# A change to a kernel

A Trainium2 kernel in raw Bass. Each change is traced through the code before it is run; then its result is given, and at the end why.

## The inputs

From the reference program:

~~~python
D_MODEL = 1024
BATCH = 1
SEQ = 256
DEPTH = 2
GRID_W = 64
CTX_LEN = 256
D_MIX = D_MODEL
HEAD_DIM = 64
CONV_CH = D_MIX // 4
CONV_K = 3
ATT_HEADS = D_MIX // 2 // HEAD_DIM
ATT_KV_HEADS = 2
ATT_GROUP = ATT_HEADS // ATT_KV_HEADS
WINDOW = 128
BLOCK = 128
GLA_HEADS = D_MIX // 4 // HEAD_DIM
GLA_DK = HEAD_DIM
GLA_DV = HEAD_DIM
GLA_RANK = 16
GLA_NORMALIZER = 16.0
GLA_CHUNK = 32
D_FF = ((8 * D_MODEL + 3 * 256 - 1) // (3 * 256)) * 256
N_MOD = 6
ROPE_BASE = 10000.0
EPS = 1e-6
COL_SIZES = (CONV_CH, CONV_CH, CONV_CH,
             ATT_HEADS * HEAD_DIM, ATT_KV_HEADS * HEAD_DIM, ATT_KV_HEADS * HEAD_DIM,
             GLA_HEADS * GLA_DK, GLA_HEADS * GLA_DK, GLA_HEADS * GLA_DV, GLA_HEADS * GLA_DV,
             2 * GLA_RANK)
N_IN = sum(COL_SIZES)
COL_SPLITS = tuple(int(v) for v in np.cumsum(COL_SIZES)[:-1])
N_MEM = 256
MLSTM_HEADS = 4
MLSTM_HEAD_DIM = D_MODEL // 16
MLSTM_WIDTH = MLSTM_HEADS * MLSTM_HEAD_DIM
MLSTM_CHUNK = 64
MLSTM_CONV = 4
def setup_inputs(seed=0):
    out = dict(first_inputs(seed))
    for name, value in second_inputs(seed + 1).items():
        if name != "x":
            out[name + "_2"] = value
    return out
def setup_inputs(seed=0):
    import zlib
    import numpy as np
    out = dict(_drawn_inputs(seed))
    spreads = {}
    factors = {'attn_sink': 3.886,
     'gla_norm_g': 3.989,
     'mlstm_b_i_2': 51.435,
     'conf_ln_b_2': 3.094,
     'norm_xattn_w_2': 3.54,
     'norm_final_w_2': 8.481,
     'mlstm_norm_w_2': 3.621}
    for name, (base, spread) in spreads.items():
        noise = np.random.default_rng([zlib.crc32(name.encode()), seed]).standard_normal(out[name].shape)
        drawn = base * np.exp(spread * noise) if base else spread * noise
        out[name] = __import__('jax').numpy.asarray(drawn.astype(out[name].dtype))
    for name, factor in factors.items():
        out[name] = (out[name] * factor).astype(out[name].dtype)
    return out
~~~

## The kernel

This version passes the check below. Parts that the changes do not touch are left out, as marked.

~~~python
from contextlib import ExitStack
import numpy as np
import concourse.bass as bass
from concourse import mybir
F32 = mybir.dt.float32
F32R = mybir.dt.float32r
U8 = mybir.dt.uint8
ALU = mybir.AluOpType
ACT = mybir.ActivationFunctionType
AX = mybir.AxisListType
P = 128
D = 1024
# ... lines 13 to 19 stand in the diff
FT = FF // P
HD = 64
N_EXP = 8
PIECE = 2048
SLOTS = 6
SPLITS = 3
AHEAD = 2
FFN_PIECES = FT + 2 * FT // 4
MOD_PIECES = 6 * D // 256
# ... lines 29 to 34 left out
    for layer in range(DEPTH):
# ... lines 36 to 38 left out
    for layer in range(DEPTH):
# ... lines 40 to 43 left out
        at[name, 0] = (n, n + width)
        n += width
    return at, n
VEC, N_VEC = vector_columns()
# ... lines 48 to 54 stand in the diff
def build(nc, A, y_out):
    with ExitStack() as ctx:
        place = {"at": -(-nc.sbuf_base // 32) * 32}
        def sb(name, shape, dt=F32, over=None):
            n = int(np.prod(shape[1:])) * (1 if dt == U8 else 4)
            at = place[over] if over else place["at"]
            if not over:
                place[name] = at
                place["at"] += -(-n // 32) * 32
            return nc.alloc_sbuf_tensor_at(name, shape, dt, offset=at)
        xT = sb("xT", [P, KT, 2 * T])
        hT = sb("hT", [P, KT, 2 * T])
        h_lo = sb("h_lo", [P, KT, 2 * T], F32R, over="hT")
        mixT = sb("mixT", [P, KT, 2 * T])
        mix_lo = sb("mix_lo", [P, KT, 2 * T], F32R, over="mixT")
        a_hi = sb("a_hi", [P, KT, 2 * T], F32R)
        Z = sb("Z", [P, FT * 2 * T])
        Zr = sb("Zr", [P, FT * 2 * T], F32R, over="Z")
        tok = sb("tok", [P, 4 * 384])
        ring = sb("ring", [P, SLOTS, PIECE])
        ring_lo = sb("ring_lo", [P, SLOTS, PIECE], F32R, over="ring")
        ring_hi = sb("ring_hi", [P, SPLITS, PIECE], F32R)
        cst = sb("cst", [P, N_CONST])
        vec = sb("vec", [P, N_VEC])
        lvl_mask = sb("lvl_mask", [P, 2 * LEVELS, P], U8)
        gate_w = sb("gate_w", [17, DEPTH, 2, 256])
# ... lines 81 to 86 stand in the diff
        Zt = Z[:, :].rearrange("p (f n) -> p f n", n=2 * T)
        hflat = hT[:, :, :].rearrange("p a b -> p (a b)")
        mixflat = mixT[:, :, :].rearrange("p a b -> p (a b)")
        def const(name, lo=0, hi=None):
            a, b = CONST[name]
            return cst[:, a + lo:(b if hi is None else a + hi)]
        def v(name, layer=0, lo=0, hi=None):
# ... lines 94 to 96 left out
        def sem(name):
            if name not in sems:
                sems[name] = ctx.enter_context(nc.semaphore(name))
            return sems[name]
        def await_next(e, name, n=1):
            k = seen[e.engine, name] = seen.get((e.engine, name), 0) + n
            e.wait_ge(sem(name), k)
# ... lines 104 to 107 left out
        def link(e, ins):
            name = f"own_{str(e.engine).split('.')[-1]}"
            ins.then_inc(sem(name), 1)
            await_next(e, name)
        def phase_end(e):
            me = {nc.tensor.engine: "pe", nc.scalar.engine: "act", nc.vector.engine: "dve"}[e.engine]
            e.drain().then_inc(sem(f"phase_{me}"), 1)
            for other in ("pe", "act", "dve"):
                if other != me:
                    await_next(e, f"phase_{other}")
        n_pieces = A["stream"].shape[0]
        stream = {"n": 0, "release": False}
        splits = {}
        LOOP = 2 * FFN_PIECES
        def piece_slot(pe, it=0):
            n = stream["n"]
            stream["n"] += 1
            pe.wait_ge(sem("piece_split"), n + 1 + it * LOOP)
            return ring_hi[:, n % SPLITS, :], ring_lo[:, n % SLOTS, :]
        def split_ahead(e, who, more=1, it=0):
            more += 0 if who in splits else AHEAD
            for n in range(splits.get(who, 0), splits.get(who, 0) + more):
                raw, hi, lo = ring[:, n % SLOTS, :], ring_hi[:, n % SPLITS, :], ring_lo[:, n % SLOTS, :]
                if who == "act":
                    e.wait_ge(sem(f"piece_in_{n % SLOTS}"), 16 * (n // SLOTS + 1) + it * (16 * LOOP // SLOTS))
                    if n >= SPLITS:
                        e.wait_ge(sem("piece_used"), n - SPLITS + 1 + it * LOOP)
                    e.activation(hi, raw, ACT.Copy).then_inc(sem("piece_rounded"), 1)
                else:
                    e.wait_ge(sem("piece_rounded"), n + 1 + it * LOOP)
                    e.tensor_tensor(lo, raw, hi.bitcast(F32), ALU.subtract).then_inc(sem("piece_split"), 1)
            splits[who] = splits.get(who, 0) + more
        def mm(pe, *args, last_of=None, **kw):
            ins = pe.matmul(*args, **kw)
            if last_of:
                ins.then_inc(sem(last_of), 1)
            elif stream["release"]:
                ins.then_inc(sem("piece_used"), 1)
                stream["release"] = False
            return ins
        def whose(g, who):
            return who or ("act" if g % 2 == 0 else "dve")
        def pe_products(pe, groups, ready, who=None):
            counts = {"act": base(pe, "product_out_act"), "dve": base(pe, "product_out_dve")}
            ends = []
            for g, (terms, rows_, n, _, held) in enumerate(groups):
# ... lines 154 to 158 left out
                for k, (stationary, moving) in enumerate(terms):
                    if g == 0:
                        await_next(pe, ready)
                    for i, (w, a) in enumerate(((hi, 0), (hi, 1), (lo, 0))):
                        last = k == len(terms) - 1 and i == 2
                        mm(pe, bank[g % 4][:, 0:n], stationary(w, a), moving(w, a), start=k == 0 and i == 0, stop=last,
                           last_of=f"product_in_{whose(g, who)}" if last else None)
# ... lines 166 to 172 left out
        def take_products(e, me, groups, who=None):
            for g, (_, rows_, n, evs, held) in enumerate(groups):
# ... lines 175 to 179 left out
                for ev in evs:
                    if ev[0] == "copy":
                        _, out, scale, a, b = ev
# ... lines 183 to 189 left out
                    else:
                        _, x, gain, a, b = ev
                        ins = e.scalar_tensor_tensor(x, bank[g % 4][0:rows_, a:b], gain, x, ALU.mult, ALU.add)
                ins.then_inc(sem(f"product_out_{me}"), 1)
        def h(part, k, a, b):
            return (h_lo if part else a_hi)[:, k, a:b]
# ... lines 196 to 206 left out
        def token_major(outs, first=0, lo=0, n=256, held="new"):
# ... lines 208 to 215 left out
        def pe_norm(pe, n0, n1):
            for k in range(KT):
                await_next(pe, "squared")
                mm(pe, bank[0][:, n0:n1], const("mean"), hT[:, k, n0:n1], start=k == 0, stop=k == KT - 1,
                   last_of="mean_square" if k == KT - 1 else None)
        def act_norm(act, n0, n1, segments, split=True):
            for k in range(KT):
                act.activation(hT[:, k, n0:n1], xT[:, k, n0:n1], ACT.Square).then_inc(sem("squared"), 1)
# ... lines 224 to 227 left out
            for k in range(KT if split else 0):
# ... lines 229 to 234 left out
                act.activation(a_hi[:, k, n0:n1], hT[:, k, n0:n1], ACT.Copy).then_inc(sem("h_rounded"), 1)
        def dve_norm(dve, n0, n1, segments, split=True):
            def rest(k):
                await_next(dve, "h_rounded")
                dve.tensor_tensor(h_lo[:, k, n0:n1], hT[:, k, n0:n1], a_hi[:, k, n0:n1].bitcast(F32),
                                  ALU.subtract).then_inc(sem("h_split"), 1)
# ... lines 241 to 252 left out
        def act_split_mix(act, kts, n):
            for k in range(kts):
                act.activation(a_hi[:, k, 0:n], mixT[:, k, 0:n], ACT.Copy).then_inc(sem("mix_rounded"), 1)
        def dve_split_mix(dve, kts, n):
            for k in range(kts):
                await_next(dve, "mix_rounded")
                dve.tensor_tensor(mix_lo[:, k, 0:n], mixT[:, k, 0:n], a_hi[:, k, 0:n].bitcast(F32),
                                  ALU.subtract).then_inc(sem("mix_split"), 1)
        THREE = ((0, 0), (0, 1), (1, 0))
# ... lines 262 to 270 stand in the diff
                    for k in range(KT):
                        if first and f == 0 and half == 0:
                            await_next(pe, "h_split")
                        for i, (wp, ap) in enumerate(THREE):
                            last = k == KT - 1 and i == 2
                            mm(pe, bank[2 * (f % 2) + half][:, 0:T],
                               w[wp][:, k * 256 + half * P:k * 256 + (half + 1) * P],
                               h(ap, k, off, off + T), start=k == 0 and i == 0, stop=last,
                               last_of="up" if last and half else None)
                stream["release"] = True
# ... lines 281 to 287 stand in the diff
                    if f == 0 and half == 1:
                        pe.wait_ge(sem("down_added"), run * 8 + d + 1)
                    for i, (wp, ap) in enumerate(THREE):
                        last = f == FT - 1 and i == 2
                        mm(pe, bank[4 + d][:, 0:T], w[wp][:, (q % 4) * 512 + d * P:(q % 4) * 512 + (d + 1) * P],
# ... lines 293 to 302 stand in the diff
                    act.activation(mixT[:, f % 2, 0:T], bank[2 * (f % 2)][:, 0:T], ACT.Silu)\
                       .then_inc(sem("silu"), 1)
                if f >= 1:
# ... lines 306 to 316 stand in the diff
                if f >= 1:
                    dve.wait_ge(sem("hidden_rounded"), run * FT + f)
# ... lines 319 to 338 stand in the diff
            n = len(units)
            s_rd, p_rdy, pt_cp, o_cp = (base(pe, x) for x in ("scores_read", "probs", "probs_turned", "heads_out"))
            for i in range(n + 2):
                if i < n:
# ... lines 343 to 345 left out
                    for j, (l, r, m) in enumerate(u["scores"]):
                        last = j == len(u["scores"]) - 1
                        mm(pe, bank[(6 if u["apart"] else 0) + i % 2][:, 0:m], l, r, start=j == 0, stop=last,
                           last_of="scores" if last and not u["apart"] else None)
# ... lines 350 to 361 left out
                if i >= 2:
# ... lines 363 to 367 left out
                    for b, vt in enumerate(u["v"]):
                        last = b == len(u["v"]) - 1
# ... lines 370 to 373 left out
        def act_attention(act, units):
            n = len(units)
            nm, td, mx = (base(act, x) for x in ("neg_max", "turned", "mixed"))
            for i in range(n + 2):
                if i < n:
# ... lines 379 to 381 left out
                    if u["apart"]:
                        act.activation(sc[:, col + 3:col + 4], sc[:, col + 1:col + 2], ACT.Exp)
                        act.activation(S[i % 2][:, 0:u["nk"]], S[i % 2][:, 0:u["nk"]], ACT.Exp,
                                       bias=sc[:, col + 1:col + 2]).then_inc(sem("exps"), 1)
# ... lines 386 to 406 left out
        def dve_attention(dve, units):
            n = len(units)
            so, ex, td = (base(dve, x) for x in ("scores", "exps", "turned"))
            for i in range(n + 1):
# ... lines 411 to 426 left out
                if i >= 1:
# ... lines 428 to 443 left out
                    dve.tensor_scalar(Sj, Sj, sc[:, col + 5:col + 6], None, ALU.mult).then_inc(sem("probs"), 1)
# ... lines 445 to 479 left out
        def pe_mod(pe, layer):
            await_next(pe, "c_split")
            for p in range(MOD_PIECES + 1):
                if p < MOD_PIECES:
# ... lines 484 to 486 left out
                    for k in range(KT):
                        for part in range(2):
                            last = k == KT - 1 and part == 1
# ... lines 490 to 492 left out
                if p >= 1:
                    pe.wait_ge(sem("mod_rows"), base(pe, "mod_rows") + p)
                    for j in (2 * p - 2, 2 * p - 1):
                        last = j == 2 * MOD_PIECES - 1
                        mm(pe, bank[4][:, 2 * j:2 * j + 2], mod_rows[:, j * P:(j + 1) * P],
                           cst[0:4, CONST["pair"][0]:CONST["pair"][1]], start=True, stop=True,
                           last_of="modulation" if last else None)
            advance(pe, "mod_rows", MOD_PIECES)
            phase_end(pe)
        def act_mod(act, layer):
# ... lines 503 to 507 left out
            act.activation(c_mat[:, :, 0:2], c, ACT.Copy).then_inc(sem("c_rounded"), 1)
# ... lines 509 to 514 left out
        def dve_mod(dve, layer):
# ... lines 516 to 521 left out
            dve.tensor_tensor(c_mat[:, :, 2:4], v("c").rearrange("p (k s) -> p k s", s=2),
                              c_mat[:, :, 0:2].bitcast(F32), ALU.subtract).then_inc(sem("c_split"), 1)
# ... lines 524 to 540 left out
        def pe_rope(pe, layer):
            for j in range(5):
                if j >= 4:
                    await_next(pe, "rotated_read")
                mm(pe, bank[j % 4][:, 0:T], const("rot"), Zt[:, 6 + j, 0:T], start=True, stop=True,
                   last_of="rotated")
# ... lines 547 to 550 left out
        def dve_rope_conv(dve, layer):
            for j in range(5):
                await_next(dve, "rotated")
                z, t = Zt[:, 6 + j, 0:T], hT[:, j, 0:T]
                dve.tensor_tensor(t, bank[j % 4][:, 0:T], const("sin"), ALU.mult).then_inc(sem("rotated_read"), 1)
                link(dve, dve.tensor_tensor(z, z, const("cos"), ALU.mult))
# ... lines 557 to 605 left out
        def pe_gla_gates(pe, layer):
            for t in range(4):
                for d in range(2):
                    ps = bank[t][:, d * 256:(d + 1) * 256]
                    mm(pe, ps, lr_ones[0:17, d, t * P:(t + 1) * P], gate_w[:, layer, d, :], start=True, stop=True,
                       last_of="gates" if d == 1 else None)
# ... lines 612 to 628 left out
        def dve_gla_gates(dve, layer):
# ... lines 630 to 637 left out
            dve.scalar_tensor_tensor(g, Z[:, 0:2048], -1.0 / 16, g, ALU.mult, ALU.add).then_inc(sem("log_gates"), 1)
# ... lines 639 to 731 left out
        def pe_gla_out(pe, layer):
# ... lines 733 to 735 left out
            for d in range(2):
                for i, t in enumerate(ORDER[d]):
# ... lines 738 to 744 left out
                    elif i > 0:
                        await_next(pe, "state")
                        pe.nop().then_inc(sem("state_used"), 1)
# ... lines 748 to 763 left out
        def act_gla_out(act, layer):
# ... lines 765 to 770 left out
            for d in range(2):
                for i, t in enumerate(ORDER[d][:3]):
# ... lines 773 to 780 left out
                    act.activation(gKt, bank[4][:, 0:256], ACT.Copy).then_inc(sem("keys_copied"), 1)
            advance(act, "keys_decayed", 1)
            phase_end(act)
        def dve_gla_out(dve, layer):
# ... lines 785 to 791 left out
            for d in range(2):
                for i, t in enumerate(ORDER[d][:3]):
# ... lines 794 to 807 left out
                    dve.nop().then_inc(sem("state"), 1)
# ... lines 809 to 813 left out
        def pe_gla_norm(pe, layer):
            for c in range(2):
                await_next(pe, "gla_squared")
                n = 2 * T if layer == 0 else T
                mm(pe, bank[4 + c][:, 0:n], const("head_mean"), gSq[:, c, 0:n], start=True, stop=True,
                   last_of="gla_mean_square")
# ... lines 820 to 823 left out
        def act_gla_norm(act, layer):
# ... lines 825 to 834 left out
            for c in range(2):
                act.activation(gSi[:, c, 0:n], Zt[:, 15 + c, 0:n], ACT.Silu).then_inc(sem("gla_silu"), 1)
# ... lines 837 to 897 left out
        def dve_b2_conv(dve, layer):
# ... lines 899 to 904 left out
            dve.tensor_tensor(z, z, t, ALU.subtract).then_inc(sem("log_f"), 1)
# ... lines 906 to 933 left out
        def pe_b2_ln(pe, layer):
            for c in range(2):
                mm(pe, bank[0][:, 0:T], const("mean"), z2(6 + c), start=c == 0, stop=c == 1,
                   last_of="ln_mean" if c == 1 else None)
            for c in range(2):
                await_next(pe, "ln_squared")
                mm(pe, bank[1][:, 0:T], const("mean"), z2(8 + c), start=c == 0, stop=c == 1,
                   last_of="ln_var" if c == 1 else None)
# ... lines 942 to 966 left out
                dve.tensor_scalar(BH[:, j, 0:P], const("strict"), f[0], None, ALU.mult)
# ... lines 968 to 972 left out
                    dve.scalar_tensor_tensor(BH[:, j, 0:P], const("ident"), i[0], BH[:, j, 0:P], ALU.mult, ALU.add)
                    dve.scalar_tensor_tensor(BH[:, j, 256:384], const("ident"), i[1], BH[:, j, 256:384],
                                             ALU.mult, ALU.add)
# ... lines 976 to 1038 left out
        def x_units():
            return [dict(apart=None, scores=[(Zt[:, h, q * P:(q + 1) * P], z2(4 + h), T)], nk=T,
                         mask=const("masks", 128, 384), init=3 * NEG, sink=None,
                         v=[tok[:, t * 768 + h * P:t * 768 + (h + 1) * P] for t in range(2)], rows=(0, P),
                         out=mixT[:, h, q * P:(q + 1) * P]) for h in range(4) for q in range(TT)]
        LG = sc[:, 0:16].rearrange("p (t e) -> p t e", t=2)
        RK = sc[:, 16:32].rearrange("p (t e) -> p t e", t=2)
        EX = sc[:, 32:48].rearrange("p (t e) -> p t e", t=2)
# ... lines 1047 to 1053 stand in the diff
            for t in range(2):
                ins = dve.tensor_tensor(CMP[:, t], LG[:, t].unsqueeze(1).to_broadcast([P, N_EXP, N_EXP]),
                                        LG[:, t].unsqueeze(2).to_broadcast([P, N_EXP, N_EXP]), ALU.is_gt)
            dve.tensor_reduce(TOP[:, :, 0], LG[:, :, :], AX.X, ALU.max)
            link(dve, dve.tensor_copy(EX[:, :, :], LG[:, :, :]))
            link(dve, dve.tensor_reduce(RK[:, :, :], CMP[:, :, :, :], AX.X, ALU.add))
            for j in range(N_EXP - 1):
                m = N_EXP - 1 - j
                link(dve, dve.tensor_tensor(EQ[:, :, 0:m], LG[:, :, j + 1:N_EXP],
                                            LG[:, :, j:j + 1].to_broadcast([P, 2, m]), ALU.is_equal))
                link(dve, dve.tensor_tensor(RK[:, :, j + 1:N_EXP], RK[:, :, j + 1:N_EXP], EQ[:, :, 0:m], ALU.add))
# ... lines 1065 to 1094 stand in the diff
                stream["release"] = False
        X_ONLY = T
        b2_seg = lambda name, layer: [(0, T, (lambda k: v(name, layer, k, k + 1)), None)]
        mem_seg = lambda layer: b2_seg("norm_x", layer) + [(T, 2 * T, (lambda k: v("norm_mem", layer, k, k + 1)), None)]
        one = lambda q, s: 1.0
        def gate_gain(which):
            return lambda d, s: modT[:, 16 + 24 * which + d, s:s + 1]
        block = ctx.enter_context(nc.Block())
        @block.sync
        def _(sp):
            for name, dst in (("xT", xT[:, :, 0:T]), ("ctxT", xT[:, :, T:2 * T]), ("vectors", vec[:, :]),
                              ("constants", cst[:, :]), ("level_masks", Z[:, 0:2 * LEVELS * P]),
                              ("gate_w", gate_w[:, :, :, :])):
                sp.dma_start(dst, A[name]).then_inc(sem("vectors_in"), 16)
            def load(n, s):
                src = A["stream"][n] if isinstance(n, int) else A["stream"][bass.ds(n, 1)].rearrange("o p c -> (o p) c")
                sp.dma_start(ring[:, s, :], src).then_inc(sem(f"piece_in_{s}"), 16)
            for s in range(SLOTS):
                load(s, s)
            rounds = n_pieces // SLOTS
            with sp.Fori(1, rounds, 1) as r:
                for s in range(SLOTS):
                    sp.wait_ge(sem("piece_used"), (r - 1) * SLOTS + s + 1)
                    load(r * SLOTS + s, s)
# ... lines 1119 to 1124 stand in the diff
        @block.tensor
        def _(pe):
            for layer in range(DEPTH):
                n = 2 * T if layer == 0 else T
# ... lines 1129 to 1149 left out
            for layer in range(DEPTH):
# ... lines 1151 to 1173 left out
                if layer == 0:
                    pe_ffn(pe, 3, first=True)
                    phase_end(pe)
                else:
# ... lines 1178 to 1188 stand in the diff
        def _(act):
            for layer in range(DEPTH):
                n = 2 * T if layer == 0 else T
                act_mod(act, layer)
# ... lines 1193 to 1213 left out
            for layer in range(DEPTH):
# ... lines 1215 to 1239 left out
                if layer == 0:
                    act_ffn(act, 3)
                    phase_end(act)
                else:
# ... lines 1244 to 1252 stand in the diff
        def _(dve):
            for layer in range(DEPTH):
                n = 2 * T if layer == 0 else T
                dve_mod(dve, layer)
# ... lines 1257 to 1263 left out
                dve_gla_levels(dve, layer)
                dve_gla_out(dve, layer)
                dve_gla_norm(dve, layer)
                dve_split_mix(dve, KT, n)
# ... lines 1268 to 1276 stand in the diff
            dve.wait_ge(sem("mem_in"), 16)
            for k in range(KT):
                dve.tensor_copy(xT[:, k, 0:T], hT[:, k, 0:T])
            phase_end(dve)
            for layer in range(DEPTH):
# ... lines 1282 to 1301 left out
                phase_end(dve)
                dve_split_mix(dve, 4, T)
                take_products(dve, "dve", out_groups(4, T, one, 4), "dve")
# ... lines 1305 to 1320 stand in the diff
        @block.gpsimd
        def _(pool):
            for other in ("pe", "act", "dve"):
# ... lines 1324 to 1329 stand in the diff
    c = {}
    c["ident"] = np.eye(P)
    c["mean"] = np.full((P, P), 1.0 / D)
    c["head_mean"] = (r[:, None] // HD == r[None, :] // HD) / HD
    c["tri"] = r[:, None] <= r[None, :]
    c["tri_r"] = r[:, None] >= r[None, :]
# ... lines 1336 to 1341 stand in the diff
            rot[m + 16, m] = -1.0
        else:
            rot[m - 16, m] = 1.0
    c["rot"] = rot
    zero = np.zeros((P, P))
    after = np.where(r[None, :] >= r[:, None], 0.0, NEG)
# ... lines 1348 to 1351 left out
    pos = np.stack([t // 64, t % 64]).astype(np.float32)
# ... lines 1353 to 1369 left out
def ffn_pieces(gate, up, down):
    g = gate.reshape(KT, P, FT, P).transpose(2, 1, 0, 3)
    u = up.reshape(KT, P, FT, P).transpose(2, 1, 0, 3)
    d = down.reshape(FT, P, 2, 512).transpose(2, 0, 1, 3).reshape(2 * FT // 4, 4, P, 512).transpose(0, 2, 1, 3)
    return [np.concatenate([g, u], 3).reshape(FT, P, PIECE), d.reshape(-1, P, PIECE)]
# ... lines 1375 to 1380 left out
def kernel(**inputs):
# ... lines 1382 to 1384 left out
    pieces = []
# ... lines 1386 to 1391 left out
        for _ in range(2 if l == 0 else 1):
            pieces += ffn_pieces(i["w_up"][l][:, 0:FF], i["w_up"][l][:, FF:2 * FF], i["w_down"][l])
    for l in range(DEPTH):
        w = i["w_in_2"][l]
        w = np.concatenate([w[:, 0:1024], w[:, 1032:3080], w[:, 1024:1032], w[:, 3080:3088],
                            np.zeros((D, 240), np.float32)], 1)
        pieces += [by_columns(w), by_columns(i["w_out_2"][l]), by_columns(i["xattn_w_q_2"][l]),
                   by_columns(i["xattn_w_kv_2"][l]), by_columns(i["xattn_w_o_2"][l], 512)]
        if l == 0:
            pieces += ffn_pieces(i["ffn_w_gate_2"][0], i["ffn_w_up_2"][0], i["ffn_w_down_2"][0])
        else:
# ... lines 1403 to 1409 stand in the diff
        vec[:, a:b] = cols
    for l in range(DEPTH):
        put("b_mod", l, columns(i["b_mod"][l]))
# ... lines 1413 to 1438 left out
    arrays = dict(
        stream=np.concatenate(pieces, 0), xT=turned(i["x"][0]), ctxT=turned(i["ctx"][0]), memT=turned(i["mem_2"][0]),
        vectors=vec, constants=consts, level_masks=level_masks, gate_w=gate_w)
    nc = bacc.Bacc("TRN2", target_bir_lowering=False, num_devices=1)
    A = {}
    for name, a in arrays.items():
        A[name] = nc.dram_tensor(f"in_{name}", a.shape, mybir.dt.from_np(a.dtype), kind="ExternalInput").ap()
# ... lines 1446 to 1450 left out
~~~

## The check

Each version is built for the chip and then run in the instruction-level simulator with its race detector on. The run must end, and the outputs must be finite and agree with the reference within bounds. A version can fail by a data race, a semaphore race, a deadlock, NaN or inf, wrong values, a read of memory that it has not written, or a refusal by the build. The simulator fills memory that was never written with NaN and refuses most reads of bytes that still belong to an earlier tile. The race detector takes semaphore waits and drains, with what follows from them, as order. Queue order serves between TensorE's matmuls and transposes, except in the row-tile case below; on another engine it does not order a compute instruction's write after an earlier compute instruction's read, whatever the distance. It also counts as data races, when nothing orders them, two engines on one PSUM bank and 32-partition quadrant, reads included; two matmuls from different row tiles of one tiling mode into one bank and quadrant; and two Pool instructions in which different Q7 cores both read or both write the same 16 partitions, the cores being counted from each operand's start partition. A wait on an engine's compute instruction covers its earlier compute instructions. Most reads of SBUF or PSUM bytes last written under another tensor's name are refused, padding included.

## Change 1, to the kernel above

~~~diff
--- before.py
+++ after.py
@@ -13,7 +13,6 @@
 KT = D // P
 T = 256
 TT = T // P
-DENSE_RUNS = 4
 EPS = 1e-6
 DEPTH = 2
 FF = 2816
@@ -48,7 +47,7 @@
 CONST = {}
 N_CONST = 0
 for _name, _w in (("ident", P), ("mean", P), ("head_mean", P), ("tri", P), ("tri_r", P), ("ones", P),
-                  ("strict", P), ("rot", P), ("pair", 2), ("masks", 7 * P), ("cos", T), ("sin", T)):
+                  ("strict", P), ("rot", P), ("pair", 2), ("iota", P), ("masks", 7 * P), ("cos", T), ("sin", T)):
     CONST[_name] = (N_CONST, N_CONST + _w)
     N_CONST += _w
 LEVELS = 7
@@ -81,6 +80,7 @@
         modT = sb("modT", [P, 48, 2])
         a1 = sb("a1", [P, 2, KT, 2])
         sc = sb("sc", [P, 96])
+        overflow = sb("overflow", [P, 1], mybir.dt.int32)
         assert place["at"] <= nc.sbuf_usable_end
         psum = ctx.enter_context(nc.psum_tensor("psum", [P, 8, 512], F32))
         bank = [psum[:, i, :] for i in range(8)]
@@ -262,9 +262,9 @@
         def hid(f, part, of=None):
             at = f * 2 * T + part * T
             return (Zr if of is None else of)[:, at:at + T]
-        def pe_ffn(pe, run, off=0, it=0, first=False):
+        def pe_ffn(pe, run, off=0, first=False):
             for f in range(FT):
-                w = piece_slot(pe, it=it)
+                w = piece_slot(pe, )
                 if f >= 2:
                     pe.wait_ge(sem("hidden_full"), run * FT + f - 1)
                 for half in range(2):
@@ -281,7 +281,7 @@
             for q in range(2 * FT):
                 half, f = divmod(q, FT)
                 if q % 4 == 0:
-                    w = piece_slot(pe, it=it)
+                    w = piece_slot(pe, )
                 if half == 0:
                     pe.wait_ge(sem("hidden"), run * FT + f + 1)
                 for d in range(4):
@@ -293,10 +293,10 @@
                            hid(f, ap), start=f == 0 and i == 0, stop=last, last_of="down" if last else None)
                 if q % 4 == 3:
                     stream["release"] = True
-        def act_ffn(act, run, it=0):
+        def act_ffn(act, run):
             for f in range(FT + 1):
                 if f < FT:
-                    split_ahead(act, "act", it=it)
+                    split_ahead(act, "act")
                     act.wait_ge(sem("up"), run * FT + f + 1)
                     if f >= 2:
                         act.wait_ge(sem("hidden_full"), run * FT + f - 1)
@@ -306,11 +306,11 @@
                     act.wait_ge(sem("hidden_full"), run * FT + f)
                     act.activation(hid(f - 1, 0), hid(f - 1, 1, Z), ACT.Copy).then_inc(sem("hidden_rounded"), 1)
             for j in range(FT // 2):
-                split_ahead(act, "act", it=it)
-        def dve_ffn(dve, run, off=0, gains=None, expert=None, it=0):
+                split_ahead(act, "act")
+        def dve_ffn(dve, run, off, gains):
             for f in range(FT + 1):
                 if f < FT:
-                    split_ahead(dve, "dve", it=it)
+                    split_ahead(dve, "dve")
                     dve.wait_ge(sem("silu"), run * FT + f + 1)
                     dve.tensor_tensor(hid(f, 1, Z), mixT[:, f % 2, 0:T], bank[2 * (f % 2) + 1][:, 0:T], ALU.mult)\
                        .then_inc(sem("hidden_full"), 1)
@@ -319,20 +319,14 @@
                     dve.tensor_tensor(hid(f - 1, 1), hid(f - 1, 1, Z), hid(f - 1, 0).bitcast(F32), ALU.subtract)\
                        .then_inc(sem("hidden"), 1)
             for j in range(FT // 2):
-                split_ahead(dve, "dve", it=it)
+                split_ahead(dve, "dve")
                 if j not in (FT // 4, FT // 2 - 1):
                     continue
                 half = int(j > FT // 4)
                 for q in range(4 * half, 4 * half + 4):
                     dve.wait_ge(sem("down"), run * 8 + q + 1)
                     ps, x = bank[4 + q % 4][:, 0:T], xT[:, q, off:off + T]
-                    if expert is not None:
-                        dve.tensor_tensor(mixT[:, 2 + q % 2, 0:T], ps, expert, ALU.mult).then_inc(sem("gated"), 1)
-                        dve.wait_ge(sem("gated"), (run - DENSE_RUNS) * 8 + q + 1)
-                        dve.tensor_tensor(x, x, mixT[:, 2 + q % 2, 0:T], ALU.add).then_inc(sem("down_added"), 1)
-                    else:
-                        dve.scalar_tensor_tensor(x, ps, gains(q), x, ALU.mult, ALU.add)\
-                           .then_inc(sem("down_added"), 1)
+                    dve.scalar_tensor_tensor(x, ps, gains(q), x, ALU.mult, ALU.add).then_inc(sem("down_added"), 1)
         S = [hT[:, i, 0:512] for i in range(2)]
         PT = [hT[:, 2 + i, 0:512] for i in range(2)]
         def pe_attention(pe, units):
@@ -1047,7 +1041,18 @@
         TOP = sc[:, 48:50].rearrange("p (t e) -> p t e", t=2)
         CMP = mixT[:, 0, 0:128].rearrange("p (t i j) -> p t i j", t=2, i=N_EXP)
         EQ = mixT[:, 1, 0:16].rearrange("p (t e) -> p t e", t=2)
-        gates_all = mixT[:, 4:8, :].rearrange("p a b -> p (a b)")
+        POS = sc[:, 52:72].rearrange("p (t e) -> p t e", t=2)
+        GT = sc[:, 72:92].rearrange("p (t e) -> p t e", t=2)
+        h_tok = Z[:, 5632:7680].rearrange("p (t n) -> p t n", t=2)
+        y_e = Z[:, 7680:8704]
+        silu_b = [Z[:, 8704 + i * 256:8960 + i * 256] for i in range(2)]
+        hid_tok = [Z[:, 9216 + i * 256:9472 + i * 256] for i in range(2)]
+        place_w = [Z[:, 9728 + i * 256:9984 + i * 256] for i in range(2)]
+        select_w = Z[:, 10240:10496].rearrange("p (t n) -> p t n", t=2)
+        select = Z[:, 10496:10752].rearrange("p (t n) -> p t n", t=2)
+        g_part = [a_hi[:, 4 * i:4 * i + 2, :].rearrange("p a b -> p (a b)") for i in range(2)]
+        def hid_e(f, part):
+            return Zr[:, (2 * f + part) * P:(2 * f + part + 1) * P]
         def router_groups():
             return token_major([LG[:, t, :] for t in range(2)], n=N_EXP)
         def dve_router(dve):
@@ -1065,30 +1070,211 @@
             link(dve, dve.tensor_scalar(RK[:, :, :], RK[:, :, :], 1.5, None, ALU.is_lt))
             dve.tensor_tensor(EX[:, :, :], EX[:, :, :], TOP[:, :, :].to_broadcast([P, 2, N_EXP]), ALU.subtract)\
                .then_inc(sem("logits_below_max"), 1)
+            dve.drain().then_inc(sem("choices"), 1)
             await_next(dve, "logits_exp")
             link(dve, dve.tensor_tensor(EX[:, :, :], EX[:, :, :], RK[:, :, :], ALU.mult))
             link(dve, dve.tensor_reduce(TOP[:, :, 0], EX[:, :, :], AX.X, ALU.add))
             link(dve, dve.reciprocal(TOP[:, :, :], TOP[:, :, :]))
-            dve.tensor_tensor(LG[:, :, :], EX[:, :, :], TOP[:, :, :].to_broadcast([P, 2, N_EXP]), ALU.mult)\
-               .then_inc(sem("gates_ready"), 1)
-            for b in range(4):
-                await_next(dve, "gates_spread")
-                dve.tensor_copy(mixT[:, 4 + b, :], bank[b][:, :])
+            dve.memset(GT[:, :, :], 0.0)
+            link(dve, dve.memset(POS[:, :, :], -1.0))
+            dve.memset(y_e, 0.0)
+            dve.memset(place_w[1], 0.0)
+            dve.tensor_tensor(GT[:, :, 0:N_EXP], EX[:, :, :], TOP[:, :, :].to_broadcast([P, 2, N_EXP]), ALU.mult)
+            await_next(dve, "choice_counts")
+            for t in range(2):
+                ins = dve.tensor_tensor(POS[:, t, 0:N_EXP], RK[:, t, :], bank[t][:, 0:N_EXP], ALU.mult)
+            link(dve, ins)
+            link(dve, dve.tensor_scalar(POS[:, :, 0:N_EXP], POS[:, :, 0:N_EXP], -1.0, None, ALU.add))
+            link(dve, dve.tensor_reduce(TOP[:, 0, :], bank[2][:, 0:N_EXP], AX.X, ALU.max))
+            link(dve, dve.tensor_scalar(TOP[:, 0, :], TOP[:, 0, :], P + 0.5, None, ALU.is_gt))
+            dve.tensor_copy(overflow[:, :], TOP[:, 0, :])
+            for t in range(2):
+                for d in range(2):
+                    await_next(dve, "h_turned")
+                    dve.tensor_copy(h_tok[:, t, d * 512:(d + 1) * 512], bank[4 + 2 * t + d][:, :])
             phase_end(dve)
         def act_router(act):
             await_next(act, "logits_below_max")
             act.activation(EX[:, :, :], EX[:, :, :], ACT.Exp).then_inc(sem("logits_exp"), 1)
             phase_end(act)
         def pe_router(pe):
-            await_next(pe, "gates_ready")
+            for t in range(2):
+                for k in range(KT):
+                    out = bank[4 + 2 * t + k // 4][:, (k % 4) * P:(k % 4 + 1) * P]
+                    for part in range(2):
+                        mm(pe, out, h(part, k, t * P, (t + 1) * P).bitcast(F32), const("ident"), start=part == 0,
+                           stop=part == 1, last_of="h_turned" if part == 1 and k % 4 == 3 else None)
+            await_next(pe, "choices")
+            mm(pe, bank[0][:, 0:N_EXP], const("tri"), RK[:, 0, :], start=True, stop=True)
+            for b, last in ((1, "tri"), (2, "ones")):
+                mm(pe, bank[b][:, 0:N_EXP], const("ones"), RK[:, 0, :], start=True, stop=False)
+                mm(pe, bank[b][:, 0:N_EXP], const(last), RK[:, 1, :], start=False, stop=True,
+                   last_of="choice_counts" if b == 2 else None)
+            phase_end(pe)
+        PAIRS = FT // 2
+        def pe_scatter(pe, pre, s, i):
+            pe.wait_ge(sem(pre + "_y_copied"), s * 2 + 2)
             for b in range(4):
-                for e in (2 * b, 2 * b + 1):
-                    for t in range(2):
-                        last = e == 2 * b + 1 and t == 1
-                        mm(pe, bank[b][:, (e % 2) * T + t * P:(e % 2) * T + (t + 1) * P],
-                           LG[:, t, e:e + 1].to_broadcast([P, P]), const("ident"), start=True, stop=True,
-                           last_of="gates_spread" if last else None)
-            phase_end(pe)
+                if b >= 2:
+                    pe.wait_ge(sem(pre + "_x_added"), s * 4 + b - 1)
+                for c in range(2):
+                    d = 2 * b + c
+                    mm(pe, bank[6 + b % 2][:, c * T:(c + 1) * T], y_e[:, d * P:(d + 1) * P], place_w[1 - i],
+                       start=True, stop=True, last_of=pre + "_scattered" if c == 1 else None)
+        def dve_add_scattered(dve, pre, s):
+            for b in range(4):
+                dve.wait_ge(sem(pre + "_scattered"), s * 4 + b + 1)
+                x = xT[:, 2 * b:2 * b + 2, 0:T]
+                dve.tensor_tensor(x, x, bank[6 + b % 2].rearrange("p (c n) -> p c n", c=2), ALU.add)\
+                   .then_inc(sem(pre + "_x_added"), 1)
+        def pe_gather(pe, pre, r):
+            pe.wait_ge(sem(pre + "_selected"), r + 1)
+            for k in range(KT):
+                for t in range(2):
+                    mm(pe, bank[6 + k // 4][:, (k % 4) * P:(k % 4 + 1) * P], h_tok[:, t, k * P:(k + 1) * P],
+                       select[:, t, :], start=t == 0, stop=t == 1,
+                       last_of=pre + "_gathered" if k == KT - 1 and t == 1 else None)
+            for t in range(2):
+                ins = pe.transpose(bank[3][:, t * P:(t + 1) * P], select_w[:, t, :], const("ident"))
+            ins.then_inc(sem(pre + "_gates_turned"), 1)
+        def act_gather(act, pre, r, i):
+            act.wait_ge(sem(pre + "_gathered"), r + 1)
+            act.activation(g_part[0], psum[:, 6:8, :].rearrange("p a b -> p (a b)"), ACT.Copy)\
+               .then_inc(sem(pre + "_slots_rounded"), 1)
+            act.wait_ge(sem(pre + "_gates_turned"), r + 1)
+            act.activation(place_w[i], bank[3][:, 0:T], ACT.Copy).then_inc(sem(pre + "_gates_placed"), 1)
+        def dve_select(dve, pre, r, e):
+            for t in range(2):
+                pos = POS[:, t, e]
+                dve.tensor_scalar(select[:, t, :], const("iota"), pos, None, ALU.is_equal)
+                ins = dve.tensor_scalar(select_w[:, t, :], const("iota"), pos, GT[:, t, e],
+                                        ALU.is_equal, ALU.mult)
+            ins.then_inc(sem(pre + "_selected"), 1)
+        def dve_gather(dve, pre, r):
+            dve.wait_ge(sem(pre + "_slots_rounded"), r + 1)
+            dve.tensor_tensor(g_part[1], psum[:, 6:8, :].rearrange("p a b -> p (a b)"), g_part[0].bitcast(F32),
+                              ALU.subtract).then_inc(sem(pre + "_slots_split"), 1)
+        def pe_expert(pe, pre, r, i, it):
+            def turn(j):
+                pe.wait_ge(sem(pre + "_full"), r * PAIRS + j + 1)
+                if j >= 2:
+                    pe.wait_ge(sem(pre + "_hidden"), r * PAIRS + j - 1)
+                if j == 1:
+                    pe.wait_ge(sem(pre + "_gates_placed"), r + 1)
+                for c in range(2):
+                    ins = pe.transpose(bank[2 + j % 2][:, c * P:(c + 1) * P], hid_tok[j % 2][:, c * P:(c + 1) * P],
+                                       const("ident"))
+                ins.then_inc(sem(pre + "_turned"), 1)
+            pe.wait_ge(sem(pre + "_slots_split"), r + 1)
+            for j in range(PAIRS):
+                if j >= 2:
+                    pe.wait_ge(sem(pre + "_full"), r * PAIRS + j - 1)
+                for c in range(2):
+                    w = piece_slot(pe, it=it)
+                    for k in range(KT):
+                        for m, (wp, ap) in enumerate(THREE):
+                            last = k == KT - 1 and m == 2
+                            mm(pe, bank[j % 2][:, c * 256:(c + 1) * 256], g_part[ap][:, k * P:(k + 1) * P],
+                               w[wp][:, k * 256:(k + 1) * 256], start=k == 0 and m == 0, stop=last,
+                               last_of=pre + "_up" if last and c else None)
+                    stream["release"] = True
+                if j >= 1:
+                    turn(j - 1)
+                if j == 2:
+                    pe_scatter(pe, pre, r, i)
+            turn(PAIRS - 1)
+            for q in range(2 * FT):
+                half, f = divmod(q, FT)
+                if q % 4 == 0:
+                    w = piece_slot(pe, it=it)
+                if half == 0 and f % 2 == 0:
+                    pe.wait_ge(sem(pre + "_hidden"), r * PAIRS + f // 2 + 1)
+                if f == 0:
+                    pe.wait_ge(sem(pre + "_y_copied"), r * 2 + half + 1)
+                for m, (wp, ap) in enumerate(THREE):
+                    last = f == FT - 1 and m == 2
+                    mm(pe, bank[4 + half], hid_e(f, ap), w[wp][:, (q % 4) * 512:(q % 4 + 1) * 512],
+                       start=f == 0 and m == 0, stop=last, last_of=pre + "_down" if last else None)
+                if q % 4 == 3:
+                    stream["release"] = True
+                if q == FT + 1:
+                    pe.wait_ge(sem(pre + "_x_added"), r * 4 + 4)
+                    pe_gather(pe, pre, r + 1)
+        def act_expert(act, pre, r, i, it):
+            for j in range(PAIRS + 1):
+                if j < PAIRS:
+                    split_ahead(act, "act", 2, it=it)
+                    act.wait_ge(sem(pre + "_up"), r * PAIRS + j + 1)
+                    if j >= 2:
+                        act.wait_ge(sem(pre + "_full"), r * PAIRS + j - 1)
+                    act.activation(silu_b[j % 2].rearrange("p (c n) -> p c n", c=2),
+                                   bank[j % 2].rearrange("p (c n) -> p c n", c=2)[:, :, 0:P], ACT.Silu)\
+                       .then_inc(sem(pre + "_silu"), 1)
+                if j >= 1:
+                    act.wait_ge(sem(pre + "_turned"), r * PAIRS + j)
+                    out = Zr[:, (j - 1) * 4 * P:j * 4 * P].rearrange("p (c u n) -> p c u n", c=2, u=2)[:, :, 0, :]
+                    act.activation(out, bank[2 + (j - 1) % 2][:, 0:T].rearrange("p (c n) -> p c n", c=2), ACT.Copy)\
+                       .then_inc(sem(pre + "_rounded"), 1)
+            for j in range(PAIRS):
+                split_ahead(act, "act", it=it)
+                if j == PAIRS // 2 + 1:
+                    act.wait_ge(sem(pre + "_down"), r * 2 + 1)
+                    act.activation(y_e[:, 0:512], bank[4], ACT.Copy).then_inc(sem(pre + "_y_copied"), 1)
+                    act_gather(act, pre, r + 1, 1 - i)
+            act.wait_ge(sem(pre + "_down"), r * 2 + 2)
+            act.activation(y_e[:, 512:1024], bank[5], ACT.Copy).then_inc(sem(pre + "_y_copied"), 1)
+        def dve_expert(dve, pre, r, i, it, following):
+            for j in range(PAIRS + 1):
+                if j < PAIRS:
+                    split_ahead(dve, "dve", 2, it=it)
+                    dve.wait_ge(sem(pre + "_silu"), r * PAIRS + j + 1)
+                    if j >= 2:
+                        dve.wait_ge(sem(pre + "_turned"), r * PAIRS + j - 1)
+                    dve.tensor_tensor(hid_tok[j % 2].rearrange("p (c n) -> p c n", c=2),
+                                      silu_b[j % 2].rearrange("p (c n) -> p c n", c=2),
+                                      bank[j % 2].rearrange("p (c n) -> p c n", c=2)[:, :, P:2 * P], ALU.mult)\
+                       .then_inc(sem(pre + "_full"), 1)
+                if j >= 1:
+                    dve.wait_ge(sem(pre + "_rounded"), r * PAIRS + j)
+                    parts = Zr[:, (j - 1) * 4 * P:j * 4 * P].rearrange("p (c u n) -> p c u n", c=2, u=2)
+                    dve.tensor_tensor(parts[:, :, 1, :], bank[2 + (j - 1) % 2][:, 0:T].rearrange("p (c n) -> p c n", c=2),
+                                      parts[:, :, 0, :].bitcast(F32), ALU.subtract).then_inc(sem(pre + "_hidden"), 1)
+                if j == 2:
+                    dve_add_scattered(dve, pre, r)
+            for j in range(PAIRS):
+                split_ahead(dve, "dve", it=it)
+                if j == 0:
+                    dve_select(dve, pre, r + 1, following)
+                if j == PAIRS // 2 + 1:
+                    dve_gather(dve, pre, r + 1)
+        def pe_experts(pe, pre, first):
+            n0 = stream["n"]
+            pe_gather(pe, pre, 0)
+            release_now(pe)
+            with pe.Fori(0, N_EXP // 2, 1) as e:
+                for i in range(2):
+                    pe_expert(pe, pre, e * 2 + i, i, e + first)
+                release_now(pe)
+            pe_scatter(pe, pre, N_EXP, 0)
+            stream["n"] = n0
+        def act_experts(act, pre, first):
+            n0 = splits["act"]
+            for _ in range(2):
+                act.nop().then_inc(sem(pre + "_y_copied"), 1)
+            act_gather(act, pre, 0, 0)
+            with act.Fori(0, N_EXP // 2, 1) as e:
+                for i in range(2):
+                    act_expert(act, pre, e * 2 + i, i, e + first)
+            splits["act"] = n0
+        def dve_experts(dve, pre, first):
+            n0 = splits["dve"]
+            dve_select(dve, pre, 0, slice(0, 1))
+            dve_gather(dve, pre, 0)
+            with dve.Fori(0, N_EXP // 2, 1) as e:
+                for i in range(2):
+                    dve_expert(dve, pre, e * 2 + i, i, e + first, bass.ds(e * 2 + i + 1, 1))
+            dve_add_scattered(dve, pre, N_EXP)
+            splits["dve"] = n0
         def release_now(pe):
             if stream["release"]:
                 pe.drain().then_inc(sem("piece_used"), 1)
@@ -1119,6 +1305,14 @@
             for s in range(n_pieces % SLOTS):
                 sp.wait_ge(sem("piece_used"), (rounds - 1) * SLOTS + s + 1)
                 load(rounds * SLOTS + s, s)
+            sp.wait_ge(sem("phase_dve"), EXPERT_PHASES)
+            with sp.If(sp.value_load(overflow[0:1, 0:1], min_val=0, max_val=1) > 0):
+                again = N_EXP * FFN_PIECES
+                with sp.Fori(0, again // SLOTS, 1) as r:
+                    for s in range(SLOTS):
+                        sp.wait_ge(sem("piece_used"), n_pieces + r * SLOTS + s - SLOTS + 1)
+                        load(r * SLOTS + (n_pieces + s - again), (n_pieces + s) % SLOTS)
+            sp.nop()
             sp.wait_ge(sem("y_ready"), 1)
             sp.dma_start(y_out, hT[:, :, 0:T]).then_inc(sem("y_stored"), 16)
             sp.wait_ge(sem("y_stored"), 16)
@@ -1178,11 +1372,11 @@
                     pe_products(pe, router_groups(), "h_split")
                     phase_end(pe)
                     pe_router(pe)
-                    release_now(pe)
-                    with pe.Fori(0, N_EXP // 2, 1) as e:
-                        for i in range(2):
-                            pe_ffn(pe, e * 2 + DENSE_RUNS + i, it=e)
-                        release_now(pe)
+                    pe_experts(pe, "e", 0)
+                    phase_end(pe)
+                    with pe.If(pe.value_load(overflow[0:1, 0:1], min_val=0, max_val=1) > 0):
+                        pe_experts(pe, "o", N_EXP // 2)
+                    pe.nop()
                     phase_end(pe)
             pe_norm(pe, 0, T)
         @block.scalar
@@ -1244,9 +1438,11 @@
                     take_products(act, "act", router_groups())
                     phase_end(act)
                     act_router(act)
-                    with act.Fori(0, N_EXP // 2, 1) as e:
-                        for i in range(2):
-                            act_ffn(act, e * 2 + DENSE_RUNS + i, it=e)
+                    act_experts(act, "e", 0)
+                    phase_end(act)
+                    with act.If(act.value_load(overflow[0:1, 0:1], min_val=0, max_val=1) > 0):
+                        act_experts(act, "o", N_EXP // 2)
+                    act.nop()
                     phase_end(act)
             act_norm(act, 0, T, [(0, T, None, None)], split=False)
         @block.vector
@@ -1268,9 +1464,9 @@
                 take_products(dve, "dve", out_groups(KT, n, gate_gain(0), 2), "dve")
                 phase_end(dve)
                 dve_norm(dve, 0, n, b1_segments(1, n))
-                dve_ffn(dve, 2 * layer, gains=lambda q: gate_gain(1)(q, 0))
+                dve_ffn(dve, 2 * layer, 0, lambda q: gate_gain(1)(q, 0))
                 if layer == 0:
-                    dve_ffn(dve, 1, T, gains=lambda q: gate_gain(1)(q, 1))
+                    dve_ffn(dve, 1, T, lambda q: gate_gain(1)(q, 1))
                 phase_end(dve)
             dve_norm(dve, 0, T, [(0, T, (lambda k: v("final1", 0, k, k + 1)), None)], split=False)
             phase_end(dve)
@@ -1305,16 +1501,19 @@
                 phase_end(dve)
                 dve_norm(dve, 0, T, b2_seg("norm_ffn", layer))
                 if layer == 0:
-                    dve_ffn(dve, 3, gains=lambda q: 1.0)
+                    dve_ffn(dve, 3, 0, lambda q: 1.0)
                     phase_end(dve)
                 else:
                     take_products(dve, "dve", router_groups())
                     phase_end(dve)
                     dve_router(dve)
-                    with dve.Fori(0, N_EXP // 2, 1) as e:
-                        for i in range(2):
-                            dve_ffn(dve, e * 2 + DENSE_RUNS + i,
-                                    expert=gates_all[:, bass.ds(e * (2 * T) + i * T, T)], it=e)
+                    dve_experts(dve, "e", 0)
+                    phase_end(dve)
+                    with dve.If(dve.value_load(overflow[0:1, 0:1], min_val=0, max_val=1) > 0):
+                        link(dve, dve.tensor_scalar(POS[:, :, :], POS[:, :, :], -float(P), None, ALU.add))
+                        dve.memset(place_w[1], 0.0)
+                        dve_experts(dve, "o", N_EXP // 2)
+                    dve.nop()
                     phase_end(dve)
             dve_norm(dve, 0, T, [(0, T, (lambda k: v("final2", 0, k, k + 1)), None)], split=False)
             dve.drain().then_inc(sem("y_ready"), 1)
@@ -1324,6 +1523,7 @@
                 pool.wait_ge(sem(f"phase_{other}"), B1_PHASES)
             pool.dma_start(xT[:, :, T:2 * T], A["memT"]).then_inc(sem("mem_in"), 16)
 N_LOADS = 6
+EXPERT_PHASES = 53
 B1_PHASES = 20
 def constants():
     r = np.arange(P)
@@ -1336,6 +1536,7 @@
     c["ones"] = np.ones((P, P))
     c["strict"] = r[:, None] > r[None, :]
     c["pair"] = (r[:, None] % 2 == np.arange(2)[None, :]) & (r[:, None] < 4)
+    c["iota"] = np.tile(r, (P, 1))
     rot = np.zeros((P, P))
     for m in range(P):
         if m % 32 < 16:
@@ -1403,7 +1604,7 @@
             pieces.append(by_columns(np.concatenate([i["router_w_2"][0], np.zeros((D, 248), np.float32)], 1)))
             for e in range(N_EXP):
                 pieces += ffn_pieces(i["moe_w_gate_2"][0, e], i["moe_w_up_2"][0, e], i["moe_w_down_2"][0, e])
-    pieces.append(np.zeros((AHEAD, P, PIECE), np.float32))
+    pieces.append(ffn_pieces(i["moe_w_gate_2"][0, 0], i["moe_w_up_2"][0, 0], i["moe_w_down_2"][0, 0])[0][0:AHEAD])
     vec = np.zeros((P, N_VEC), np.float32)
     def put(name, layer, cols):
         a, b = VEC[name, layer]
~~~

### Trace

1. Hunks in order.
 - `DENSE_RUNS` goes. `iota` adds 128 constant columns, and `overflow` is a new int32 [P,1].
 - `pe_ffn`, `act_ffn` and `dve_ffn` lose `it` and `expert`.
 - `gates_all` goes. POS and GT views of `sc`, Z views from column 5632 to 10752, `g_part` over `a_hi` and `hid_e` over `Zr` come in.
 - The router now makes positions, gates, `overflow` and `h_tok` in banks 0-2 and 4-7.
 - New gather, scatter and expert functions use banks 0-7 and semaphores prefixed "e_" and "o_".
 - SP gets a conditional reload. PE, ACT and DVE get an `If` on `overflow`.
 - `EXPERT_PHASES = 53`, the `iota` data, and the last AHEAD pieces become expert 0's first two.

2. Space. Named tensors: four of 16384 make 65536, Z 45056, tok 6144, ring 49152, ring_hi 24576, cst 2562*4 = 10248, lvl_mask 1792, gate_w 4096, modT 384, a1 128, sc 384, overflow 32: 207528 bytes. About 208 KiB = 212992 is usable, which leaves 5464 bytes for `vec` and the base. N_VEC stands in omitted lines. The growth is 544 bytes, so a refusal is not indicated.

3. Z layout. `hid_e(21,1)` ends at 44*128 = 5632, where `h_tok` starts; `select` ends at 10752 of 11264. `hid_e` is written through Zr by ACT and DVE and read through Zr. `h_tok`, `y_e`, `place_w` and `select` are written and read as Z. `place_w[1]` and `y_e` are memset before the first scatter. No foreign-name read arises.

4. Router. `tri[k,m]` is k<=m, so bank 0 holds inclusive counts, bank 1 adds the first half's total, and bank 2 the total. POS = RK*count-1 gives -1 for an unchosen token. Columns 8 and 9 hold -1, and GT there is 0, so select number 8 is empty. TOP is rewritten after it was read for GT: is that a write after a read without order? `link(dve, ins)` and the following links come between and cover the earlier instruction. `choices` follows the linked RK. Each DVE instruction there has at most one PSUM input.

5. Stream counts. An expert uses 22+11 = 33 pieces, an iteration 66, which 6 and 3 divide. At up trip j, ACT rounds to index 2j+3 and needs `piece_used` 2j+1, released by the first product of c=1, whose piece was split one trip earlier. At down j=6 ACT rounds index 30 and needs 28; piece 27 ends at q=23 and is released by the first product of `pe_gather`. That gather waits `x_added` r*4+4 (DVE j==2) and `_selected` r+2 (DVE down j==0), both earlier. No cycle here.

6. Banks. Bank j%2 is rewritten after `_full` r*11+j-1. Banks 2 and 3 are rewritten after `_hidden` of pair j-2. The gather's transposes into bank 3 come after all of half 0's waits, up to `_hidden` r*11+11; `turn(1)` waits `_gates_placed`. Scatter b=2 waits the first add and b=3 the second. The next scatter follows `_slots_split`, which DVE issues after ACT's read. For the last scatter, DVE's read of gather 8 is at down j=6, and PE's last two pieces (31, 32) need splits issued after it. Bank 4 waits `_y_copied` r*2+1, bank 5 r*2+2. The Trainium skill's PSUM page calls any two engines on one bank and quadrant a collision; every pair here is ordered.

7. Buffers across experts. `y_e`: ACT writes after `_down`, with the scatter earlier on PE. The two nops make the count 2+2r, so scatter r's wait of 2r+2 means both halves of the previous expert. `place_w[1-i]` holds expert r-1's gates: expert 0 uses 0, expert 7 uses 1, and `pe_scatter(pe, pre, N_EXP, 0)` reads 1. `select` is overwritten after DVE waited `_silu`, which ACT issues after `_gates_turned` and `_gathered`. `hid_tok` waits `_turned`, `silu_b` waits `_full`. `g_part` is rewritten after `_gathered`, behind all up products.

8. Values. Gather gives features by slots, up gives slots by [gate, up] columns, transposes restore the hidden dimension, down gives slots by 512, scatter weights by gate back to tokens. A count above 128 takes the second pass with POS lowered by 128, where zeroed `place_w[1]` annuls the stale `y_e` in the first scatter.

9. SP reload. The source index is n-264; n = n_pieces maps to expert 0's piece 2, which follows the two AHEAD pieces; 44*6 = 264 loads end at n_pieces-1. The waits are `piece_used` n-5, the previous holder of the slot. Python's `n0` resets fit `it` = 4..7. For 53: 20 phases for block 1's layers, 21 final1, 22 memory copy, leaving 31. With C common phases per layer, layer 0's C+1 and layer 1's C+2 through the router make 2C+3 = 31, C=14. This fits the router's end, after `overflow` is written; omitted lines prevent a full count.

10. Conditional counts. Inside DVE's `If` stands `link(dve, dve.tensor_scalar(POS...` . `link` increments `own_...` at run time and `seen` at build time. If the branch is skipped, the semaphore stays one below Python's count, and any later `link` on DVE would wait for ever. What follows is `phase_end`, which uses `phase_` names, and `dve_norm(..., split=False)`. The printed part of `dve_norm` has no `link`; lines 241-252 are left out. Whether they link a reciprocal cannot be read. The Trainium skill's VectorE page says that AWS's compiler treats a same-engine read-after-write as needing a semaphore, so a norm of two dependent instructions may contain a `link`. If the branch is taken, the counts match.

11. Remaining operands. `POS[:, t, e]` with `bass.ds` is an fp32 [P,1] scalar, GT too. The ACT copy of banks 6-7 is a contiguous 1024-element read. `overflow` is read on each engine after a phase end. Dense calls match their new signatures.

12. Weighing. The printed lines show ordered reuse, correct counts and no deadlock inside the expert loop. The riskiest new access is PE's last scatter into banks 6-7 while DVE may still read gather 8; `piece_split` for pieces 31 and 32 closes it. The one open fault is a hang after a skipped branch, should the hidden norm lines use `link`. The forecast is a pass, with that hang as the main alternative.

Verdict before the run: it passes the check (chance of passing: 60 in 100).

### Result

The version passed the check.

## Why change 1 passed

A near version deadlocked:

~~~text
DeadlockException: Deadlock detected!
simulate(): machine quiescent with 15 timeline(s) still parked — deadlock:
  Core 0: PE waits for DVE, DVE waits for ACT, ACT waits for PE.
  The program has branches, so an instruction said to be still to come may never run.
  Core 0: PE is stuck at I-14879 (Matmult, kernel.py:141): e_x_added (Sem176) is 0 and must be >= 1. DVE I-27044 (TensorTensor, kernel.py:1128) would add 1, but comes 14 instructions after I-27016, where DVE is stuck; 11 more instructions would add to it.
[cut]
~~~

From that version to this one:

~~~diff
--- before.py
+++ after.py
@@ -1240,5 +1240,5 @@
                     dve.tensor_tensor(parts[:, :, 1, :], bank[2 + (j - 1) % 2][:, 0:T].rearrange("p (c n) -> p c n", c=2),
                                       parts[:, :, 0, :].bitcast(F32), ALU.subtract).then_inc(sem(pre + "_hidden"), 1)
-                if j == 4:
+                if j == 2:
                     dve_add_scattered(dve, pre, r)
             for j in range(PAIRS):
~~~

The narrowest place is the first scatter, which PE enters inside its trip `j == 2`. For block `b` of 2, `pe_scatter` waits for `_x_added` to reach s*4+1, so DVE must reach `dve_add_scattered` using only what PE issued before that point.

With `if j == 2:` it can. DVE's trip 2 needs `_silu` for pair 2, whose products precede the scatter. It needs `_turned` from `turn(0)`, and `_rounded` fed by `turn(1)`, which precedes `pe_scatter`. `_scattered` for blocks 0 and 1 needs no add.

With `if j == 4:` DVE must first pass trip 3. There ACT rounds piece indices 8 and 9. Index 9 needs `piece_used` 7, that is, piece 6, the first piece of pair 3, which PE reaches only after the scatter. DVE's split waits for that rounding.

This is the message's ring: PE waits for DVE, DVE for ACT, ACT for PE, with `e_x_added` 0 where 1 is needed. The message does not name DVE's wait, so `piece_rounded` is the likely one. The 12 possible adders match eight in the loop body and four in the last scatter. The rule comes from the code's in-order queues and the message.

On a chip. No chip run of this version is shown, and a pass in the simulator leaves that open.

The trace in hindsight. The forecast was right. Step 6 lists the scatter's waits on the adds and step 5 the gather's, but neither runs DVE's trip 2 against PE's position, so step 12's "no deadlock inside the expert loop" lacked the test that matters; the claim itself is true.

Step 2 is false: "207528 bytes" omits the padding of `cst` from 10248 to 10272. The listed tensors take 207552, leaving 5440 of 212992, before `vec` and the base.

Recounted and sound: step 5's indices (trip `j` rounds to 2j+3; down trip 6 needs 28), step 7's counts and step 9's 264.

Steps 2, 9 and 10 rest partly on left-out lines. The build settles space. The run does not show whether the branch was taken: if it was skipped, the pass settles step 10's doubt about a skipped `link`; if it was taken, the doubt remains.

To carry over. When one engine's loop contains a wait on work that another engine does at a chosen trip, check that every wait the second engine meets before that work is fed by instructions the first engine issues before its own wait, the weight-ring waits included.
